# A change to a kernel

A Trainium2 kernel in Tile. Each change is traced through the code before it is run; then its result is given, and at the end why.

## The inputs

From the reference program:

~~~python
D_MODEL = 1024
BATCH = 1
SEQ = 512
DEPTH = 2
DEC_BATCH = 8
DEC_SEQ = 1
PAST_LEN = 4096
PAGE_SIZE = 128
N_MIXERS = 2
N_HGRN = (DEPTH + 1) // 2
N_POOL = DEPTH // 2
HGRN_EXPAND = 128
HGRN_HEADS = D_MODEL // HGRN_EXPAND
HGRN_DK = HGRN_EXPAND
HGRN_DV = D_MODEL // HGRN_HEADS
HGRN_KTOT = HGRN_HEADS * HGRN_DK
HGRN_VTOT = HGRN_HEADS * HGRN_DV
HGRN_CHUNK = 32
POOL_WINDOWS = (2, 4, 8, 16)
POOL_GROUPS = len(POOL_WINDOWS)
POOL_GW = D_MODEL // POOL_GROUPS
POOL_HIST = max(POOL_WINDOWS) - 1
D_FF = 4 * D_MODEL
EPS = 1e-6
kernel_name = "hgrn2_pool_interleaved_decode_step"
_drawn_inputs = setup_inputs
def setup_inputs(seed: int = 0) -> dict:
    key = jax.random.key(seed)
    ks = jax.random.split(key, 20)
    nrm = lambda k, shape, s: jax.random.normal(k, shape, jnp.float32) * s
    gain = lambda k, shape: 1.0 + nrm(k, shape, 0.05)
    return {
        "x_prompt": nrm(ks[0], (BATCH, SEQ, D_MODEL), 1.0),
        "x_sample": nrm(ks[1], (DEC_BATCH, DEC_SEQ, D_MODEL), 1.0),
        "state_hgrn": nrm(ks[2], (N_HGRN, DEC_BATCH, HGRN_HEADS, HGRN_DK, HGRN_DV), 0.5),
        "state_pool": nrm(ks[3], (N_POOL, DEC_BATCH, POOL_HIST, D_MODEL), 1.0),
        "hgrn_norm": gain(ks[4], (N_HGRN, D_MODEL)),
        "hgrn_w_in": nrm(ks[5], (N_HGRN, D_MODEL, 2 * HGRN_KTOT + 2 * HGRN_VTOT), D_MODEL ** -0.5),
        "hgrn_lb": nrm(ks[6], (N_HGRN + 1, HGRN_KTOT), 0.1),
        "hgrn_onorm": gain(ks[7], (N_HGRN, HGRN_VTOT)),
        "hgrn_w_out": nrm(ks[8], (N_HGRN, HGRN_VTOT, D_MODEL), HGRN_VTOT ** -0.5),
        "pool_norm": gain(ks[9], (N_POOL, D_MODEL)),
        "pool_w": nrm(ks[10], (N_POOL, POOL_GROUPS, POOL_GW, POOL_GW), POOL_GW ** -0.5),
        "pool_scale": gain(ks[11], (N_POOL, D_MODEL)),
        "mlp_norm": gain(ks[12], (DEPTH, D_MODEL)),
        "mlp_up": nrm(ks[13], (DEPTH, D_MODEL, D_FF), D_MODEL ** -0.5),
        "mlp_down": nrm(ks[14], (DEPTH, D_FF, D_MODEL), D_FF ** -0.5),
        "final_norm": gain(ks[15], (D_MODEL,)),
    }
def setup_inputs(seed=0):
    import zlib
    import numpy as np
    out = dict(_drawn_inputs(seed))
    spreads = {}
    factors = {}
    for name, (base, spread) in spreads.items():
        noise = np.random.default_rng([zlib.crc32(name.encode()), seed]).standard_normal(out[name].shape)
        drawn = base * np.exp(spread * noise) if base else spread * noise
        out[name] = __import__('jax').numpy.asarray(drawn.astype(out[name].dtype))
    for name, factor in factors.items():
        out[name] = (out[name] * factor).astype(out[name].dtype)
    return out
~~~

## The kernel

This version passes the check below.

~~~python
from contextlib import ExitStack
import numpy as np
import concourse.bass as bass
import concourse.tile as tile
from concourse import mybir
F32 = mybir.dt.float32
F32R = mybir.dt.float32r
U8 = mybir.dt.uint8
AF = mybir.ActivationFunctionType
ALU = mybir.AluOpType
PSUM = bass.MemoryType.PSUM
P = 128
D = 1024
NT = D // P
L = 512
NB = 8
T = L + NB
HT = T // 2
H = 8
NJ = L // P
NS = NB + 1
FF = 4096
NF = FF // P
G = 8
GATED = 5
AGAIN = 3
SOON = 3
SUMS = 2
SLOTS = 24
EXTRA = 2
DEPTH = 2
FIRST_STEPS = (5, 2, 1, 1, 2, 3, 2, 2)
STEPS, LAST_STEPS = (4, 2, 1, 1, 2, 2, 3, 2), (3, 2, 2, 1, 1, 1, 2, 1)
SAMPLE, LAST_SAMPLE = (6, 3, 4, 1, 1), (5, 2, 3, 0, 1)
STATE = (7, 4)
EARLY = 2
WARM = 14
HIST = 15
EPS = 1e-6
QS = float(P) ** -0.5
WINS = (2, 4, 8, 16)
V_HN, V_LB0, V_LB1, V_ON, V_PN, V_PS, V_M0, V_M1, V_FN = (8 * i for i in range(9))
K_ID = 0
K_INV = K_ID + P
K_END = K_INV + 4 * 16
LEVELS = (1, 4, 16)
M_LEV = {b: 384 * i for i, b in enumerate(LEVELS)}
M_END = 384 * 3
def _constants():
    n = np.zeros((P, K_END), np.float32)
    n[:, K_ID:K_ID + P] = np.eye(P)
    for i, w in enumerate(WINS):
        n[:, K_INV + 16 * i:K_INV + 16 * i + 16] = 1.0 / np.minimum(w, np.arange(16) + 1)
    m = np.zeros((P, M_END), np.float32)
    s = np.arange(P)
    for b in LEVELS:
        blk = P // (4 * b)
        one = np.zeros((P, blk, 6, b), np.float32)
        for k in range(blk):
            for i, run in enumerate((0, 1, 2, 0, 1, 0)):
                one[(s // (4 * b) == k) & (s // b % 4 == run), k, i, :] = 1
        one = one.reshape(P, 192)
        m[:, M_LEV[b]:M_LEV[b] + 384] = np.concatenate([one, one], 1)
    return n, m
def _order():
    mlp0 = 4 * H + NT
    n = 2 * G * (NF // G)
    pool = mlp0 + n
    mlp1 = pool + 2
    down = pool - NT
    out = [(i, False) for i in range(down + 2)]
    out += [(pool + c, None) for c in range(2)]
    out += [(i, False) for i in range(down + 2, pool)]
    out += [(i, True) for i in range(down, down + AGAIN)]
    out += [(mlp1 + m, m > 2) for m in range(G)]
    out += [(mlp1 + G + m, True) for m in range(SOON)]
    out += [(mlp1 + m, m % 2 == 0) for m in range(G)]
    out += [(i, False) for i in range(mlp1 + G + SOON, mlp1 + n)]
    return out
class _Mix:
    def __init__(self):
        self.now = 0
        self.sides = []
        self.running = False
    def spawn(self, steps, delay=0):
        self.sides.append([self.now + delay, steps])
        if not self.running:
            self._run()
    def tick(self):
        self.now += 1
        self._run()
    def _run(self):
        self.running = True
        for side in list(self.sides):
            while side[0] <= self.now:
                try:
                    side[0] = self.now + next(side[1])
                except StopIteration:
                    self.sides.remove(side)
                    break
        self.running = False
    def drain(self):
        while self.sides:
            self.tick()
def _kernel(ctx, tc, wall, xT, vec, kst, msk, s0, hist, y_o, sp_o, ss_o, pp_o, ps_o):
    nc = tc.nc
    ctx.enter_context(tc.manual_schedule(engines={mybir.EngineType.PE}))
    cp = ctx.enter_context(tc.tile_pool(name="const", bufs=1))
    rp = ctx.enter_context(tc.tile_pool(name="raw", bufs=3))
    sp = ctx.enter_context(tc.tile_pool(name="slots", bufs=SLOTS))
    pa = ctx.enter_context(tc.tile_pool(name="pa", bufs=2, space=PSUM))
    pr = ctx.enter_context(tc.tile_pool(name="pr", bufs=4, space=PSUM))
    mix = _Mix()
    taken = [0]
    extra = []
    lent = []
    def slot(shape, name):
        if extra and name in ("wh", "wl"):
            lent.append(extra.pop()(shape, F32R, name="wx", bufs=EXTRA))
            return lent[-1]
        taken[0] += 1
        assert taken[0] <= SLOTS, (name, taken)
        return sp.tile(shape, F32R, name=name, tag="s", bufs=SLOTS)
    def give(n):
        taken[0] -= n
    def free(w):
        for t in w:
            i = next((i for i, e in enumerate(lent) if e is t), None)
            if i is None:
                give(1)
            else:
                lent.pop(i)
                extra.append(mp.tile)
    def pair(name):
        t = slot([P, 2, T], name)
        return t[:, 0, :], t[:, 1, :]
    order = _order()
    raw, ahead, halved = [], [], [0]
    depth = [DEPTH]
    def load():
        if order:
            i, engine = order.pop(0)
            w = rp.tile([P, NT, P], F32, name="w")
            nc.sync.dma_start(w, wall[i].rearrange("p (k m) -> p k m", m=P))
            raw.append((w, engine))
    pool_w = []
    def split():
        w, engine = raw.pop(0)
        if engine is None:
            wh, wl = (pp.tile([P, NT, P], F32R, name=n, bufs=2) for n in ("poolwh", "poolwl"))
        else:
            wh, wl = slot([P, NT, P], "wh"), slot([P, NT, P], "wl")
        ks = slice(0, NT // 2), slice(NT // 2, NT)
        def low(wait):
            for k in ks:
                yield wait
                (nc.gpsimd if engine else nc.vector).tensor_tensor(wl[:, k], w[:, k], wh[:, k], op=ALU.subtract)
            halved[0] -= 1
        halved[0] += 1
        for k in ks:
            nc.scalar.copy(wh[:, k], w[:, k])
        mix.spawn(low(1 if mix.now > 16 and not engine and mix.now < 230 else 0))
        (pool_w if engine is None else ahead).append((wh, wl))
    def top_up():
        while raw and len(ahead) < depth[0] and taken[0] + 2 <= SLOTS + len(extra):
            split()
        while order and len(raw) < 2 and len(raw) + halved[0] < 3:
            load()
    def weights():
        while not ahead:
            split()
        got = ahead.pop(0)
        top_up()
        return got
    def tick():
        top_up()
        mix.tick()
    vt = cp.tile([P, 72], F32, name="vt")
    kt = cp.tile([P, K_END], F32, name="kt")
    x = cp.tile([P, NT, T], F32, name="x")
    ident = kt[:, K_ID:K_ID + P]
    nc.sync.dma_start(vt, vec)
    load()
    for i in range(NT):
        nc.sync.dma_start(x[:, i, :], xT[:, i, :])
    load()
    mean_w = cp.tile([P, P], F32, name="mean_w")
    nc.vector.memset(mean_w, 1.0 / D)
    head_w = cp.tile([P, P], F32, name="head_w")
    nc.vector.memset(head_w, 1.0 / P)
    eps_t = cp.tile([P, 1], F32, name="eps_t")
    nc.vector.memset(eps_t, EPS)
    lb = cp.tile([P, 8], F32, name="lb")
    lb1 = cp.tile([P, 8], F32, name="lb1")
    nlb1 = cp.tile([P, 8], F32, name="nlb1")
    lmax = cp.tile([P, 8], F32, name="lmax")
    le = cp.tile([P, 2, 8], F32, name="le")
    lsum = cp.tile([P, 8], F32, name="lsum")
    nc.vector.tensor_tensor(lmax, vt[:, V_LB0:V_LB0 + 8], vt[:, V_LB1:V_LB1 + 8], op=ALU.max)
    for i in range(2):
        nc.vector.tensor_tensor(le[:, i, :], vt[:, V_LB0 + 8 * i:V_LB0 + 8 * i + 8], lmax, op=ALU.subtract)
    nc.scalar.activation(le, le, AF.Exp)
    nc.scalar.activation(lmax[:, 0:1], eps_t, AF.Sqrt)
    nc.vector.tensor_tensor(lsum, le[:, 0, :], le[:, 1, :], op=ALU.add)
    nc.vector.reciprocal(lsum, lsum)
    nc.vector.tensor_tensor(lb, le[:, 0, :], lsum, op=ALU.mult)
    nc.vector.tensor_scalar(lb1, lb, -1.0, 1.0, op0=ALU.mult, op1=ALU.add)
    nc.vector.tensor_scalar(nlb1, lb1, -1.0, None, op0=ALU.mult)
    split()
    def halves(t):
        return t.rearrange("p (h n) -> p h n", h=2)
    def span(h):
        return slice(0, T) if h is None else slice(h * HT, (h + 1) * HT)
    def wide(t, h):
        return halves(t) if h is None else t[:, span(h)]
    def mm3(out, lhs, rhs, first, last):
        for n, (a, b) in enumerate(((0, 0), (0, 1), (1, 0))):
            for o, r in zip(out, rhs):
                nc.tensor.matmul(o, lhs[a], r[b], start=first and n == 0, stop=last and n == 2)
    def product(w, u, h=None):
        if h is None:
            acc = pa.tile([P, 2, 512], F32, name="acc")
            out, hs, step = [acc[:, 0, :HT], acc[:, 1, :HT]], (0, 1), 2
        else:
            acc = pr.tile([P, 512], F32, name="pr")
            out, hs, step = [acc[:, :HT]], (h,), 4
        for k in range(NT):
            mm3(out, [p[:, k, :] for p in w], [[p[:, span(i)] for p in u[k]] for i in hs], k == 0, k == NT - 1)
            if (k + 1) % step == 0:
                tick()
        return acc[:, :, :HT] if h is None else acc[:, :HT]
    def use(u, h=None):
        w = weights()
        acc = product(w, u, h)
        free(w)
        return acc
    def split_norm(u, i, g, h=None):
        gc = vt[:, g + i:g + i + 1]
        s = span(h)
        nc.scalar.activation(u[0][:, s], x[:, i, s], AF.Identity, scale=gc)
        nc.vector.scalar_tensor_tensor(u[1][:, s], x[:, i, s], gc, u[0][:, s], op0=ALU.mult, op1=ALU.subtract)
    def squares(state, pool, i, h=None, add_engine=None, apart=False):
        s = span(h)
        if "sum" not in state:
            state["sum"] = pool.tile([P, T], F32, name="sqs", bufs=SUMS)
            state["begun"] = set()
        new = not state["begun"] & ({h, None} if h is not None else {0, 1, None})
        state["begun"].add(h)
        sq = state["sum"] if new else pool.tile([P, T], F32, name="sq", bufs=2)
        nc.scalar.activation(sq[:, s], x[:, i, s], AF.Square)
        if apart:
            state["last"] = sq
        elif not new:
            (add_engine or nc.vector).tensor_tensor(state["sum"][:, s], state["sum"][:, s], sq[:, s], op=ALU.add)
    def rstd(r, state, pool, hs=(0, 1)):
        for h in hs:
            s = span(h)
            ps = pr.tile([P, 512], F32, name="pr")
            last = state.pop("last", None)
            nc.tensor.matmul(ps[:, :HT], mean_w, state["sum"][:, s], start=True, stop=last is None)
            if last is not None:
                nc.tensor.matmul(ps[:, :HT], mean_w, last[:, s], start=False, stop=True)
            t = pool.tile([P, HT], F32, name="Y" if pool is hp else "rs", bufs=5 if pool is hp else 2)
            nc.scalar.activation(t, ps[:, :HT], AF.Sqrt, bias=eps_t)
            nc.vector.reciprocal(r[:, s], t)
        yield 0
    hctx = ExitStack()
    hp = hctx.enter_context(tc.tile_pool(name="h", bufs=1))
    warm = hp.tile([P, NJ, P], F32, name="oT")[:, 0, :]
    nc.gpsimd.memset(warm, 0.0)
    ps = pr.tile([P, 512], F32, name="pr")
    for i in range(WARM):
        nc.tensor.matmul(ps[:, :P], warm, warm, start=True, stop=True)
    held = ExitStack()
    held.enter_context(tc.manual_schedule(engines={mybir.EngineType.PE, mybir.EngineType.DVE}))
    uin, parts = [], []
    with tc.manual_schedule(engines={mybir.EngineType.Activation}):
        for i in range(NT):
            uin.append(pair("u"))
            split_norm(uin[i], i, V_HN)
        split()
        for i, (n, b) in enumerate((("og", 1), ("z", 2), ("z", 2), ("sg", 2), ("sg", 2), ("f", 1), ("k", 1), ("gs", 1))):
            t = hp.tile([P, T], F32, name=n, bufs=b)
            parts.append(t)
            if i % 4 == 3:
                nc.vector.tensor_tensor(t, x[:, i, :], x[:, i, :], op=ALU.mult)
            else:
                nc.scalar.activation(t, x[:, i, :], AF.Square)
            if i % 2:
                nc.vector.tensor_tensor(t, t, parts[i - 1], op=ALU.add)
    load()
    mt = hp.tile([P, M_END], U8, name="mt")
    nc.sync.dma_start(kt, kst)
    for c in range(0, M_END, 384):
        mf = hp.tile([P, 384], F32, name="W", bufs=2)
        nc.sync.dma_start(mf, msk[:, c:c + 384])
        nc.gpsimd.tensor_copy(mt[:, c:c + 384], mf)
    v8 = cp.tile([P, H, NB], F32, name="v8")
    osm, gs8, og8, sq8 = (hp.tile([P, H, NS], F32, name=n) for n in ("osm", "gs8", "og8", "sq8"))
    A = hp.tile([P, NJ, P], F32, name="A")
    nc.gpsimd.memset(A, 0.0)
    half_w = hp.tile([P, NJ], F32, name="half_w")
    nc.gpsimd.memset(half_w, -0.5)
    ones = hp.tile([P, 1], F32, name="ones")
    nc.gpsimd.memset(ones, 1.0)
    on = [None] * H
    normed, came, whole = [], [], set()
    r1 = hp.tile([P, T], F32, name="r1")
    first = []
    def project():
        acc = first.pop(0) if first else [use(uin)]
        z = hp.tile([P, T], F32, name="z", bufs=2)
        for h, a in zip((None,) if len(acc) == 1 else (0, 1), acc):
            nc.vector.tensor_tensor(wide(z, h), a, wide(r1, h), op=ALU.mult)
        return z
    def gate_key(h, c):
        fz = early_z.pop(0) if early_z else project()
        sg = hp.tile([P, T], F32, name="sg", bufs=2)
        nc.scalar.activation(sg, fz, AF.Sigmoid)
        f = hp.tile([P, T], F32, name="f")
        nc.vector.tensor_scalar(f, sg, lb1[:, h:h + 1], lb[:, h:h + 1], op0=ALU.mult, op1=ALU.add)
        k = hp.tile([P, T], F32, name="k")
        nc.scalar.activation(k, sg, AF.Identity, scale=nlb1[:, h:h + 1], bias=lb1[:, h:h + 1])
        c.update(f=f, k=k, Y=[k], R=[f])
    def decay_keys(c):
        for b in LEVELS:
            n = L // b
            R = c["R"][-1]
            R2 = hp.tile([P, n // 2], F32, name=f"R{2 * b}")
            R4 = hp.tile([P, n // 4], F32, name=f"R{4 * b}", bufs=2)
            Y2 = hp.tile([P, L], F32, name="Y", bufs=5)
            nc.vector.tensor_tensor(R2, R[:, 0:n:2], R[:, 1:n:2], op=ALU.mult)
            decay(Y2, c["Y"][-1], R, b, 0)
            decay(Y2, Y2, R2, 2 * b, 0)
            nc.vector.tensor_tensor(R4, R2[:, 0::2], R2[:, 1::2], op=ALU.mult)
            c["Y"].append(Y2)
            c["R"].append(R4)
            yield 1
        R = c["R"][-1]
        Y2 = hp.tile([P, L], F32, name="Y", bufs=5)
        decay(Y2, c["Y"][-1], R, 64, 0)
        c["Y"].append(Y2)
        c["R128"] = hp.tile([P, NJ], F32, name="R128", bufs=2)
        nc.vector.tensor_tensor(c["R128"], R[:, 0::2], R[:, 1::2], op=ALU.mult)
    def runs(t, b, s=2):
        return t[:, :L].rearrange("p (k s b) -> p k s b", s=s, b=b)
    def times(out, a, R):
        nc.vector.tensor_tensor(out, a, R.unsqueeze(len(out.shape) - 1).broadcast_to(out.shape), op=ALU.mult)
    def decay(out, X, R, b, side):
        a, o = runs(X, b), runs(out, b)
        times(o[:, :, side, :], a[:, :, side, :], R[:, 1 - side:L // b:2])
        if X is not out:
            nc.scalar.copy(o[:, :, 1 - side, :], a[:, :, 1 - side, :])
    def query(c):
        qz = early_z.pop(0) if early_z else project()
        qg = hp.tile([P, T], F32, name="sg", bufs=2)
        nc.scalar.activation(qg, qz, AF.Sigmoid)
        q = c["q"] = hp.tile([P, 1 + T], F32, name="q", bufs=2)
        nc.gpsimd.memset(q[:, 0:1], 0.0)
        nc.vector.scalar_tensor_tensor(q[:, 1:], qz, QS, qg, op0=ALU.mult, op1=ALU.mult)
        c["X"], c["W"] = [q], []
        moving(c, 0)
    def moving(c, lev):
        b = LEVELS[lev]
        n = L // b
        R = c["R"][lev][:, :n].rearrange("p (k s) -> p k s", s=4)
        X = runs(c["X"][-1], b, 4)
        W = hp.tile([P, n // 4, 6, b], F32, name="W", bufs=2)
        X4 = hp.tile([P, L], F32, name="X", bufs=4)
        Xo = runs(X4, b, 4)
        nc.scalar.copy(W[:, :, 0:3, :], X[:, :, 1:4, :])
        times(W[:, :, 4, :], X[:, :, 3, :], R[:, :, 2])
        times(W[:, :, 3::2, :], W[:, :, 1::3, :], R[:, :, 1:2].broadcast_to([P, n // 4, 2]))
        nc.scalar.copy(Xo[:, :, 0, :], X[:, :, 0, :])
        times(Xo[:, :, 1, :], X[:, :, 1, :], R[:, :, 0])
        times(Xo[:, :, 2:4, :], W[:, :, 3::2, :], R[:, :, 0:1].broadcast_to([P, n // 4, 2]))
        c["X"].append(X4)
        c["W"].append(W)
    def level(c, lev):
        b = LEVELS[lev]
        Y = c["Y"][lev]
        Wf = c["W"][lev].rearrange("p k s b -> p (k s b)")
        Av = A.rearrange("p j (k s b) -> p (j k) s b", s=4, b=b)
        kk = L // b // 8
        mv = mt[:, M_LEV[b]:M_LEV[b] + 384].rearrange("p (k s b) -> p k s b", s=6, b=b)
        for jj in range(2):
            ps = pr.tile([P, 512], F32, name="pr")
            for j in range(2):
                t0 = jj * 2 + j
                nc.tensor.matmul(ps[:, j * 192:(j + 1) * 192], Y[:, t0 * P:(t0 + 1) * P], Wf[:, t0 * 192:(t0 + 1) * 192], start=True, stop=True)
            pv = ps[:, :384].rearrange("p (k s b) -> p k s b", s=6, b=b)
            s = 0
            for d in range(1, 4):
                n = 4 - d
                nc.vector.copy_predicated(
                    Av[:, jj * kk:(jj + 1) * kk, d:4, :].rearrange("p k s b -> p k (s b)"),
                    mv[:, :, s:s + n, :].rearrange("p k s b -> p k (s b)"),
                    pv[:, :, s:s + n, :].rearrange("p k s b -> p k (s b)"))
                s += n
    outs, gates = {}, {}
    def recurrence(h, c):
        d = FIRST_STEPS if h == 0 else STEPS if h < H - 1 else LAST_STEPS
        yield 1
        moving(c, 1)
        yield d[0] - 1
        level(c, 0)
        moving(c, 2)
        X128 = hp.tile([P, L], F32, name="X", bufs=4)
        decay(X128, c["X"][-1], c["R"][-1], 64, 1)
        yield d[1]
        level(c, 1)
        yield d[2]
        level(c, 2)
        yield d[3]
        v = c["v"]
        vps = pr.tile([P, NJ, P], F32, name="pr")
        for j in range(NJ):
            nc.tensor.transpose(vps[:, j, :], v[:, j * P:(j + 1) * P], ident)
        vT = hp.tile([P, NJ, P], F32, name="vT")
        nc.scalar.copy(vT, vps)
        kps = pr.tile([P, NJ, P], F32, name="pr")
        for j in range(NJ):
            nc.tensor.transpose(kps[:, j, :], c["Y"][-1][:, j * P:(j + 1) * P], ident)
        kT = hp.tile([P, NJ, P], F32, name="kT")
        nc.scalar.copy(kT, kps)
        yield d[4]
        ups = pr.tile([P, NJ, P], F32, name="pr")
        for j in range(NJ):
            nc.tensor.matmul(ups[:, j, :], kT[:, j, :], vT[:, j, :], start=True, stop=True)
        S = hp.tile([P, NJ, P], F32, name="S")
        nc.scalar.copy(S[:, 0, :], ups[:, 0, :])
        for j in range(1, NJ):
            nc.vector.scalar_tensor_tensor(S[:, j, :], S[:, j - 1, :], c["R128"][:, j:j + 1], ups[:, j, :], op0=ALU.mult, op1=ALU.add)
        nc.sync.dma_start(sp_o[:, h, :], S[:, NJ - 1, :])
        ps = pr.tile([P, 512], F32, name="pr")
        X, Y = c["X"][3], c["Y"][3]
        for j in range(NJ):
            nc.tensor.matmul(ps[:64, j * 64:(j + 1) * 64], Y[:, j * P:j * P + 64], X[:, j * P + 64:(j + 1) * P], start=True, stop=True)
        nc.scalar.copy(A[:64, :, 64:], ps[:64, :256].rearrange("p (j t) -> p j t", t=64))
        yield d[5]
        ops = pr.tile([P, NJ, P], F32, name="pr")
        for j in range(NJ):
            nc.tensor.matmul(ops[:, j, :], A[:, j, :], vT[:, j, :], start=True, stop=j == 0)
            if j:
                nc.tensor.matmul(ops[:, j, :], X128[:, j * P:(j + 1) * P], S[:, j - 1, :], start=False, stop=True)
        late_ps = pr.tile([P, 512], F32, name="pr")
        nc.tensor.matmul(late_ps[:, 0:1], S[:, NJ - 1, :], c["q"][:, L:L + 1], start=True, stop=True)
        ss = hp.tile([P, NJ], F32, name="ss", bufs=2)
        oT = hp.tile([P, NJ, P], F32, name="oT")
        for j in range(NJ):
            nc.scalar.activation(oT[:, j, :], ops[:, j, :], AF.Square, accum_out=ss[:, j:j + 1])
        ms = hp.tile([P, NJ], F32, name="ms", bufs=2)
        nc.gpsimd.tensor_scalar(ms, ss, 1.0 / P, EPS, op0=ALU.mult, op1=ALU.add)
        rs = hp.tile([P, NJ], F32, name="rs4", bufs=2)
        nc.gpsimd.tensor_tensor(rs, ms, half_w, op=ALU.pow)
        yield d[6]
        nc.vector.tensor_copy(osm[:, h, 0:1], late_ps[:, 0:1])
        came.append(h)
        if len(came) == 2 * H:
            mix.spawn(late())
        for j in range(NJ):
            nc.scalar.activation(oT[:, j, :], ops[:, j, :], AF.Identity, scale=rs[:, j:j + 1])
        yield d[7]
        ps = pr.tile([P, NJ, P], F32, name="pr")
        for j in range(NJ):
            nc.tensor.transpose(ps[:, j, :], oT[:, j, :], ident)
        o = hp.tile([P, L], F32, name="o", bufs=2)
        nc.scalar.copy(o, ps.rearrange("p j t -> p (j t)"))
        outs[h] = o
        gated(h)
    def samples(h, c):
        NH = NB // 2
        d = LAST_SAMPLE if h == H - 1 else SAMPLE
        st = [hp.tile([P, NH, P + 1], F32, name="st", bufs=2) for _ in range(2)]
        for a in range(2):
            nc.sync.dma_start(st[a][:, :, :P], s0[:, h, a * NH:(a + 1) * NH])
        f, k, q = c["f"][:, L:], c["k"][:, L:], c["q"][:, L + 1:]
        fkq = hp.tile([P, 4, NB], F32, name="fkq")
        nc.gpsimd.tensor_tensor(fkq[:, 0, :], k, q, op=ALU.mult)
        nc.gpsimd.tensor_tensor(fkq[:, 1, :], f, q, op=ALU.mult)
        nc.gpsimd.tensor_copy(fkq[:, 2, :], f)
        nc.gpsimd.tensor_copy(fkq[:, 3, :], k)
        yield d[0]
        ps = pr.tile([P, 512], F32, name="pr")
        nc.tensor.transpose(ps[:3 * NB, :P], fkq[:, 1:4, :].rearrange("p n b -> p (n b)"), ident)
        nc.tensor.matmul(ps[:3 * NB, P:P + 1], fkq[:, 0:3, :].rearrange("p n b -> p (n b)"), ones, start=True, stop=True)
        rows = hp.tile([3 * NB, P + 1], F32, name="rows")
        nc.scalar.copy(rows, ps[:3 * NB, :P + 1])
        dr = tc.dram_tile([3 * NB, P + 1], F32, name=f"rows{h}")
        nc.sync.dma_start(dr, rows)
        drs.append(dr)
        tq = []
        for a in range(2):
            t = hp.tile([P, NH, P + 1], F32, name="bc", bufs=2)
            nc.sync.dma_start(t, dr[a * NH:(a + 1) * NH, :].unsqueeze(0).broadcast_to([P, NH, P + 1]))
            tq.append(t)
        yield d[1]
        for a in range(2):
            nc.gpsimd.tensor_copy(st[a][:, :, P:P + 1], c["v"][:, L + a * NH:L + (a + 1) * NH].unsqueeze(2))
        nc.gpsimd.tensor_copy(v8[:, h, :], c["v"][:, L:])
        yield d[2]
        for a in range(2):
            nc.vector.tensor_tensor(tq[a], tq[a], st[a], op=ALU.mult)
            yield d[3]
        yield d[4]
        for a in range(2):
            nc.vector.reduce_sum(osm[:, h, 1 + a * NH:1 + (a + 1) * NH], tq[a], axis=mybir.AxisListType.X)
        came.append(h)
        if len(came) == 2 * H:
            mix.spawn(late())
    drs = []
    def new_states():
        NH = NB // 2
        for h in range(H):
            for a in range(2):
                b = slice(a * NH, (a + 1) * NH)
                st = sn.tile([P, NH, P], F32, name="st", bufs=2)
                nc.sync.dma_start(st, s0[:, h, b])
                tf, tk = (sn.tile([P, NH, P], F32, name="bc", bufs=4) for _ in range(2))
                for n, t in ((1, tf), (2, tk)):
                    nc.sync.dma_start(t, drs[h][n * NB + a * NH:n * NB + (a + 1) * NH, :P].unsqueeze(0).broadcast_to([P, NH, P]))
                yield STATE[0]
                nc.gpsimd.tensor_tensor(st, st, tf, op=ALU.mult)
                nc.gpsimd.tensor_tensor(tk, tk, v8[:, h, b].unsqueeze(2).broadcast_to([P, NH, P]), op=ALU.mult)
                nc.gpsimd.tensor_tensor(st, st, tk, op=ALU.add)
                yield STATE[1]
                nc.sync.dma_start(ss_o[:, h, b], st)
        states.clear()
    def late():
        nc.vector.tensor_tensor(sq8, osm, osm, op=ALU.mult)
        yield 1
        n = H * NS
        ps = pr.tile([P, 512], F32, name="pr")
        nc.tensor.matmul(ps[:n, 0:1], sq8.rearrange("p h n -> p (h n)"), head_w[:, 0:1], start=True, stop=True)
        nr = hp.tile([n, 1], F32, name="nr")
        nc.vector.tensor_scalar(nr, ps[:n, 0:1], EPS, None, op0=ALU.add)
        nc.gpsimd.tensor_tensor(nr, nr, half_w[:n, 0:1], op=ALU.pow)
        yield 2
        nd = hp.tile([n, n], F32, name="nd")
        nc.vector.tensor_scalar(nd, ident[:n, :n], nr, float(P), op0=ALU.mult, op1=ALU.mult)
        nps = pr.tile([P, H, NS], F32, name="pr")
        nc.tensor.matmul(nps.rearrange("p h n -> p (h n)"), head_w[:n, :], nd, start=True, stop=True)
        nc.vector.tensor_tensor(og8, osm, nps, op=ALU.mult)
        normed.append(True)
        late_out(range(H))
    def late_out(hs):
        hs = [h for h in hs if normed and on[h] and h not in whole]
        whole.update(hs)
        for h in hs:
            nc.vector.tensor_tensor(og8[:, h, :], og8[:, h, :], gs8[:, h, :], op=ALU.mult)
        for h in hs:
            nc.scalar.copy(on[h][0][:, L - 1:], og8[:, h, :])
        for h in hs:
            nc.vector.tensor_tensor(on[h][1][:, L - 1:], og8[:, h, :], on[h][0][:, L - 1:], op=ALU.subtract)
    def gate(h):
        gz = project()
        gs = hp.tile([P, T], F32, name="gs")
        nc.scalar.activation(gs, gz, AF.Sigmoid)
        def rest():
            yield 1
            nc.vector.tensor_scalar(gs8[:, h, :], gs[:, L - 1:], vt[:, V_ON + h:V_ON + h + 1], None, op0=ALU.mult)
            gates[h] = gs
            gated(h)
        mix.spawn(rest())
    def gated(h):
        if h in gates and h in outs:
            mix.spawn(output(h))
    def output(h):
        og = hp.tile([P, T], F32, name="og")
        s = slice(0, L - 1)
        nc.vector.scalar_tensor_tensor(og[:, s], outs[h][:, 1:], vt[:, V_ON + h:V_ON + h + 1], gates[h][:, s], op0=ALU.mult, op1=ALU.mult)
        on[h] = pair("on")
        nc.scalar.copy(on[h][0][:, s], og[:, s])
        yield 1
        nc.vector.tensor_tensor(on[h][1][:, s], og[:, s], on[h][0][:, s], op=ALU.subtract)
        late_out([h])
    means = [pr.tile([P, 512], F32, name="pr") for _ in range(2)]
    def mean(i):
        for h in range(2):
            nc.tensor.matmul(means[h][:, :HT], mean_w, parts[i][:, span(h)], start=i == 1, stop=i == NT - 1)
    def means_in():
        for i in range(1, NT - 2, 2):
            mean(i)
            yield 1
        mean(NT - 1)
        for h in range(2):
            t = hp.tile([P, HT], F32, name="Y", bufs=5)
            nc.scalar.activation(t, means[h][:, :HT], AF.Sqrt, bias=eps_t)
            nc.vector.reciprocal(r1[:, span(h)], t)
    mix.spawn(means_in(), 5)
    first = [[use(uin)], [use(uin)]]
    w = weights()
    first.append([product(w, uin, h) for h in range(2)])
    free(w)
    early_z = [project() for _ in range(3)]
    for h in range(H):
        c = {}
        gate_key(h, c)
        if h:
            mix.spawn(decay_keys(c))
            query(c)
        else:
            query(c)
            mix.spawn(decay_keys(c))
        mix.spawn(recurrence(h, c))
        mix.spawn(samples(h, c), 1)
        c["v"] = early_z.pop(0) if early_z else project()
        if h < GATED:
            gate(h)
    for h in range(GATED, H):
        gate(h)
    mix.drain()
    held.close()
    give(NT)
    hctx.close()
    np_ = ctx.enter_context(tc.tile_pool(name="norm", bufs=1))
    def new_r():
        return np_.tile([P, T], F32, name="r2", bufs=2)
    u = []
    state = {}
    early = [weights() for _ in range(EARLY)]
    for h in range(2):
        for m, w in enumerate(early):
            nc.vector.tensor_tensor(x[:, m, span(h)], x[:, m, span(h)], product(w, on, h), op=ALU.add)
    for w in early:
        free(w)
    for m in range(NT):
        if m >= EARLY:
            acc = use(on)
            nc.vector.tensor_tensor(halves(x[:, m, :]), halves(x[:, m, :]), acc, op=ALU.add)
        u.append(pair("u"))
        split_norm(u[m], m, V_M0)
        squares(state, np_, m)
    give(H)
    r = new_r()
    mix.spawn(rstd(r, state, np_), 3)
    mp = ctx.enter_context(tc.tile_pool(name="m", bufs=2))
    extra += [mp.tile] * EXTRA
    sctx, steady = ExitStack(), ExitStack()
    sn = sctx.enter_context(tc.tile_pool(name="states", bufs=1))
    states = [True]
    mix.spawn(new_states(), 8)
    steady.enter_context(tc.manual_schedule(engines={mybir.EngineType.SP}))
    def mlp(u, r, after, full, apart=False, before_last=None):
        for g in range(NF // G):
            if g == NF // G - 1 and before_last:
                before_last()
            a = []
            def up_part(m, h):
                acc = use(u, h)
                def rest():
                    s = span(h)
                    if len(a) == m:
                        a.append(pair("a"))
                    t = mp.tile([P, T], F32, name="t")
                    nc.vector.scalar_tensor_tensor(wide(t, h), acc, 0.0, wide(r, h), op0=ALU.max, op1=ALU.mult)
                    nc.scalar.activation(t[:, s], t[:, s], AF.Square)
                    nc.scalar.copy(a[m][0][:, s], t[:, s])
                    nc.vector.tensor_tensor(a[m][1][:, s], t[:, s], a[m][0][:, s], op=ALU.subtract)
                return rest
            def down_part(m, w, h):
                acc = product(w, a, h)
                xs = wide(x[:, m, :], h)
                nc.vector.tensor_tensor(xs, xs, acc, op=ALU.add)
            soon = []
            if g == 0 and apart:
                for h in range(2):
                    rest = None
                    for m in range(G):
                        then = up_part(m, h)
                        if rest:
                            rest()
                        rest = then
                    rest()
                    for m in range(SOON if h == 0 else 0):
                        soon.append(weights())
                        down_part(m, soon[m], 0)
            else:
                for m in range(G):
                    up_part(m, None)()
            last = g == NF // G - 1
            if last:
                give(NT)
            for m in range(full if last else NT):
                w = soon[m] if m < len(soon) else weights()
                down_part(m, w, 1 if m < len(soon) else None)
                free(w)
                if last:
                    after(m, None)
            if last:
                kept = {}
                for m in range(full, NT):
                    w = weights()
                    down_part(m, w, 0)
                    if m < AGAIN:
                        free(w)
                    else:
                        kept[m] = w
                    after(m, 0)
                depth[0] = 1
                for m in [*range(AGAIN, NT), *range(full, AGAIN)]:
                    w = kept[m] if m in kept else weights()
                    down_part(m, w, 1)
                    free(w)
                    after(m, 1)
                    if m == NT - 1:
                        depth[0] = DEPTH
            give(G)
    E = HIST + HT
    ht = rp.tile([P, NT, HIST, NB], F32, name="w")
    nc.sync.dma_start(ht, hist)
    hsum = cp.tile([P, NT, NB], F32, name="hsum")
    pp = pe = ph = None
    def open_pool():
        nonlocal pp, pe, ph
        assert not states
        steady.close()
        sctx.close()
        pp = ctx.enter_context(tc.tile_pool(name="pool", bufs=1))
        pe = pp.tile([P, NT, HIST + T], F32, name="pe")
        nc.gpsimd.memset(pe[:, :, :HIST], 0.0)
        ph = pp.tile([P, NT, NB], F32, name="ph")
    for gi, w in enumerate(WINS):
        nc.vector.reduce_sum(hsum[:, 2 * gi:2 * gi + 2], ht[:, 2 * gi:2 * gi + 2, HIST - w + 1:, :].rearrange("p t j b -> p t b j"), axis=mybir.AxisListType.X)
    r_p = new_r()
    state_p, state_m, state_f = {}, {}, {}
    u1, zs = [], {}
    def unpooled(i, h):
        zh = pp.tile([P, HT + NB], F32R, name="zh", bufs=4)
        zl = pp.tile([P, HT + NB], F32R, name="zl", bufs=4)
        gc = vt[:, V_PN + i:V_PN + i + 1]
        nc.scalar.activation(zh[:, :HT], x[:, i, span(h)], AF.Identity, scale=gc)
        nc.vector.scalar_tensor_tensor(zl[:, :HT], x[:, i, span(h)], gc, zh[:, :HT], op0=ALU.mult, op1=ALU.subtract)
        if h == 1:
            nc.scalar.copy(zh[:, HT:], hsum[:, i, :])
            nc.vector.tensor_tensor(zl[:, HT:], hsum[:, i, :], zh[:, HT:], op=ALU.subtract)
        zs[i, h] = zh, zl
    def mapped(gi, h):
        n = HT + NB * h
        w = pool_w[gi // 2]
        acc = pa.tile([P, 2, 512], F32, name="acc")
        for m in range(2):
            for k in range(2):
                c = gi % 2 * 4 + m * 2 + k
                mm3([acc[:, m, :n]], [p[:, c, :] for p in w], [[p[:, :n] for p in zs[2 * gi + k, h]]], k == 0, k == 1)
        for m in range(2):
            i = 2 * gi + m
            sc = vt[:, V_PS + i:V_PS + i + 1]
            nc.scalar.activation(pe[:, i, HIST + h * HT:HIST + (h + 1) * HT], acc[:, m, :HT], AF.Identity, scale=sc)
            if h == 1:
                nc.scalar.activation(ph[:, i, :], acc[:, m, HT:n], AF.Identity, scale=sc)
        yield 0
    def windows(gi, h, n):
        w = WINS[gi]
        ii = slice(2 * gi, 2 * gi + 2)
        pg = pe[:, ii, h * HT:h * HT + E]
        xg = x[:, ii, span(h)]
        (nc.vector if h else nc.gpsimd).tensor_tensor(pg[:, :, HIST:], pg[:, :, HIST:], r_p[:, span(h)].unsqueeze(1).broadcast_to([P, 2, HT]), op=ALU.mult)
        nc.gpsimd.tensor_tensor(xg, xg, pg[:, :, HIST:], op=ALU.subtract)
        hi = E if h == 0 else HIST + L - HT
        s, d, b = pg, 1, HIST - (w - 1)
        while d < w:
            b += d
            s2 = pp.tile([P, 2, E], F32, name="s", bufs=3)
            nc.vector.tensor_tensor(s2[:, :, b:hi], s[:, :, b:hi], s[:, :, b - d:hi - d], op=ALU.add)
            s, d = s2, 2 * d
        c = w if h == 0 else 0
        nc.vector.scalar_tensor_tensor(xg[:, :, c:hi - HIST], s[:, :, HIST + c:hi], 1.0 / w, xg[:, :, c:hi - HIST], op0=ALU.mult, op1=ALU.add)
        t = pp.tile([P, 2, 16], F32, name="few", bufs=2)
        if h == 0:
            inv = kt[:, K_INV + 16 * gi:K_INV + 16 * gi + w].unsqueeze(1).broadcast_to([P, 2, w])
            nc.vector.tensor_tensor(t[:, :, :w], s[:, :, HIST:HIST + w], inv, op=ALU.mult)
            nc.vector.tensor_tensor(xg[:, :, :w], xg[:, :, :w], t[:, :, :w], op=ALU.add)
        else:
            nc.vector.tensor_tensor(t[:, :, :NB], pg[:, :, hi:], ph[:, ii, :], op=ALU.add)
            nc.vector.scalar_tensor_tensor(xg[:, :, L - HT:], t[:, :, :NB], 1.0 / w, xg[:, :, L - HT:], op0=ALU.mult, op1=ALU.add)
        for i in (2 * gi, 2 * gi + 1):
            if h == 0:
                u1.append(pair("u"))
            split_norm(u1[i], i, V_M1, h)
            squares(state_m, np_, i, h, add_engine=nc.gpsimd if h == 0 or n < 2 else nc.vector)
    def pool_states():
        n = HIST + NB
        tok = pp.tile([P, NT, n], F32, name="tok")
        nc.gpsimd.tensor_tensor(tok, x[:, :, L - HIST:], r_p[:, L - HIST:].unsqueeze(1).broadcast_to([P, NT, n]), op=ALU.mult)
        nc.gpsimd.tensor_tensor(tok, tok, vt[:, V_PN:V_PN + NT].unsqueeze(2).broadcast_to([P, NT, n]), op=ALU.mult)
        nc.sync.dma_start(pp_o, tok[:, :, :HIST])
        nc.sync.dma_start(ps_o[:, :, :HIST - 1, :], hist[:, :, 1:, :])
        nc.sync.dma_start(ps_o[:, :, HIST - 1, :], tok[:, :, HIST:])
    def pool_half(h):
        yield from rstd(r_p, state_p, np_, (h,))
        if h == 1:
            pool_states()
        for n, gi in enumerate((0, 1, 2, 3) if h == 0 else (2, 3, 0, 1)):
            yield 1 if n == 0 else 2
            windows(gi, h, n)
        if h == 0:
            r_m.append(new_r())
        mix.spawn(rstd(r_m[0], state_m, np_, (h,)), 8 if h == 0 else 14)
    done = [set(), set()]
    def after_mlp0(m, h):
        squares(state_p, np_, m, h, add_engine=nc.gpsimd)
        unpooled(m, h)
        done[h].add(m)
        if m ^ 1 in done[h]:
            mix.spawn(mapped(m // 2, h), 4)
        if len(done[h]) == NT:
            mix.spawn(pool_half(h), 3)
    r_m = []
    mlp(u, r, after_mlp0, 0, before_last=open_pool)
    r_f = new_r()
    def final(h):
        yield from rstd(r_f, state_f, np_, (h,))
        for i in range(NT):
            if h == 0:
                yield 1
            y = pe[:, i, h * HT:(h + 1) * HT]
            engine = nc.gpsimd if h == 1 and i % 3 == 2 else nc.vector
            engine.tensor_tensor(y, y, r_f[:, span(h)], op=ALU.mult)
            if i % 2:
                nc.sync.dma_start(y_o[:, i - 1:i + 1, span(h)], pe[:, i - 1:i + 1, h * HT:(h + 1) * HT])
    def after_mlp1(m, h):
        squares(state_f, np_, m, h, apart=h == 1 and m == NT - 1)
        s = span(h)
        nc.scalar.activation(pe[:, m, s], x[:, m, s], AF.Identity, scale=vt[:, V_FN + m:V_FN + m + 1])
        if m == NT - 1:
            mix.spawn(final(h), 3 if h == 0 else 0)
    mlp(u1, r_m[0], after_mlp1, AGAIN, True)
    mix.drain()
def _chunks(w_in, w_out, up, down, pool):
    out = []
    def cols(w, c):
        return w[:, c * P:(c + 1) * P].reshape(-1, P, P).transpose(1, 0, 2)
    for h in range(H):
        for part in (1, 0, 2):
            out.append(cols(w_in, part * H + h))
        if h < GATED:
            out.append(cols(w_in, 3 * H + h))
    for h in range(GATED, H):
        out.append(cols(w_in, 3 * H + h))
    for m in range(NT):
        out.append(cols(w_out, m))
    for layer in range(2):
        for g in range(NF // G):
            for m in range(G):
                out.append(cols(up[layer], g * G + m))
            for m in range(NT):
                out.append(cols(down[layer][g * G * P:(g + 1) * G * P], m))
        if layer == 0:
            t = pool.reshape(4, 2, P, 2, P).transpose(0, 3, 1, 2, 4).reshape(2, 8, P, P)
            out += [c.transpose(1, 0, 2) for c in t]
    return np.stack([c.reshape(P, D) for c in out])
def _columns(v):
    return np.asarray(v).reshape(-1, NT, P).transpose(2, 0, 1).reshape(P, -1)
def kernel(x_prompt, x_sample, state_hgrn, state_pool, hgrn_norm, hgrn_w_in, hgrn_lb, hgrn_onorm,
           hgrn_w_out, pool_norm, pool_w, pool_scale, mlp_norm, mlp_up, mlp_down, final_norm):
    import concourse.bacc as bacc
    from concourse.bass_utils import run_bass_kernel_spmd
    a = np.asarray
    x = np.concatenate([a(x_prompt)[0], a(x_sample)[:, 0]], 0)
    kst, msk = _constants()
    ins = {
        "wall": _chunks(a(hgrn_w_in)[0], a(hgrn_w_out)[0], a(mlp_up), a(mlp_down), a(pool_w)[0]),
        "xT": x.T.reshape(NT, P, T).transpose(1, 0, 2),
        "vec": np.concatenate([_columns(v) for v in (hgrn_norm, hgrn_lb, hgrn_onorm, pool_norm, pool_scale, mlp_norm, final_norm)], 1),
        "kst": kst,
        "msk": msk,
        "s0": a(state_hgrn)[0].transpose(3, 1, 0, 2),
        "hist": a(state_pool)[0].transpose(2, 1, 0).reshape(NT, P, HIST, NB).transpose(1, 0, 2, 3),
    }
    outs = {
        "y_o": (P, NT, T),
        "sp_o": (P, H, P),
        "ss_o": (P, H, NB, P),
        "pp_o": (P, NT, HIST),
        "ps_o": (P, NT, HIST, NB),
    }
    nc = bacc.Bacc("TRN2", target_bir_lowering=False, num_devices=1)
    ins = {n: np.ascontiguousarray(v) for n, v in ins.items()}
    args = [nc.dram_tensor(n, v.shape, mybir.dt.from_np(v.dtype), kind="ExternalInput").ap() for n, v in ins.items()]
    args += [nc.dram_tensor(n, s, F32, kind="ExternalOutput").ap() for n, s in outs.items()]
    with tile.TileContext(nc, schedule_with_timeline_sim=True) as tc:
        with ExitStack() as ctx:
            _kernel(ctx, tc, *args)
    got = run_bass_kernel_spmd(nc, [ins], core_ids=[0]).results[0]
    y = got["y_o"].transpose(1, 0, 2).reshape(D, T).T
    sp = got["sp_o"].transpose(1, 0, 2)[None, None]
    ss = got["ss_o"].transpose(2, 1, 3, 0)[None]
    pp = got["pp_o"].transpose(2, 1, 0).reshape(1, 1, HIST, D)
    ps = got["ps_o"].transpose(3, 2, 1, 0).reshape(1, NB, HIST, D)
    return tuple(np.ascontiguousarray(v) for v in (y[None, :L], y[L:, None], sp, ss, pp, ps))
~~~

## The check

Each version is built for the chip and then run in the instruction-level simulator with its race detector on. The run must end, and the outputs must be finite and agree with the reference within bounds. A version can fail by a data race, a semaphore race, a deadlock, NaN or inf, wrong values, a read of memory that it has not written, or a refusal by the build. The simulator fills memory that was never written with NaN and refuses most reads of bytes that still belong to an earlier tile. Tile gives a tile its slot at its first write; tiles of one tag take their slots in the order in which the code first writes them, while other ready work may be reordered; a deadlock over slots is found when the kernel is built. The race detector takes semaphore waits and drains, with what follows from them, as order. Queue order serves between TensorE's matmuls and transposes, except in the row-tile case below; on another engine it does not order a compute instruction's write after an earlier compute instruction's read, whatever the distance. It also counts as data races, when nothing orders them, two engines on one PSUM bank and 32-partition quadrant, reads included; two matmuls from different row tiles of one tiling mode into one bank and quadrant; and two Pool instructions in which different Q7 cores both read or both write the same 16 partitions, the cores being counted from each operand's start partition. A wait on an engine's compute instruction covers its earlier compute instructions. Most reads of SBUF or PSUM bytes last written under another tensor's name are refused, padding included.

## Change 1, to the kernel above

~~~diff
--- before.py
+++ after.py
@@ -29,9 +29,9 @@
 SLOTS = 24
 EXTRA = 2
 DEPTH = 2
-FIRST_STEPS = (5, 2, 1, 1, 2, 3, 2, 2)
-STEPS, LAST_STEPS = (4, 2, 1, 1, 2, 2, 3, 2), (3, 2, 2, 1, 1, 1, 2, 1)
-SAMPLE, LAST_SAMPLE = (6, 3, 4, 1, 1), (5, 2, 3, 0, 1)
+FIRST_STEPS = (6, 2, 2, 2, 2, 2, 3, 2)
+STEPS, NEXT_STEPS, LAST_STEPS = (6, 2, 2, 2, 2, 2, 3, 2), (5, 2, 1, 1, 2, 2, 3, 2), (3, 2, 2, 1, 1, 1, 2, 1)
+SAMPLE, LAST_SAMPLE = (4, 4, 4, 1, 1), (5, 2, 3, 0, 1)
 STATE = (7, 4)
 EARLY = 2
 WARM = 14
@@ -260,7 +260,7 @@
             nc.tensor.matmul(ps[:, :HT], mean_w, state["sum"][:, s], start=True, stop=last is None)
             if last is not None:
                 nc.tensor.matmul(ps[:, :HT], mean_w, last[:, s], start=False, stop=True)
-            t = pool.tile([P, HT], F32, name="Y" if pool is hp else "rs", bufs=5 if pool is hp else 2)
+            t = pool.tile([P, HT], F32, name="Y" if pool is hp else "rs", bufs=6 if pool is hp else 2)
             nc.scalar.activation(t, ps[:, :HT], AF.Sqrt, bias=eps_t)
             nc.vector.reciprocal(r[:, s], t)
         yield 0
@@ -279,7 +279,7 @@
             uin.append(pair("u"))
             split_norm(uin[i], i, V_HN)
         split()
-        for i, (n, b) in enumerate((("og", 1), ("z", 2), ("z", 2), ("sg", 2), ("sg", 2), ("f", 1), ("k", 1), ("gs", 1))):
+        for i, (n, b) in enumerate((("og", 1), ("z", 3), ("z", 3), ("sg", 2), ("sg", 2), ("f", 1), ("k", 1), ("gs", 1))):
             t = hp.tile([P, T], F32, name=n, bufs=b)
             parts.append(t)
             if i % 4 == 3:
@@ -309,7 +309,7 @@
     first = []
     def project():
         acc = first.pop(0) if first else [use(uin)]
-        z = hp.tile([P, T], F32, name="z", bufs=2)
+        z = hp.tile([P, T], F32, name="z", bufs=3)
         for h, a in zip((None,) if len(acc) == 1 else (0, 1), acc):
             nc.vector.tensor_tensor(wide(z, h), a, wide(r1, h), op=ALU.mult)
         return z
@@ -328,7 +328,7 @@
             R = c["R"][-1]
             R2 = hp.tile([P, n // 2], F32, name=f"R{2 * b}")
             R4 = hp.tile([P, n // 4], F32, name=f"R{4 * b}", bufs=2)
-            Y2 = hp.tile([P, L], F32, name="Y", bufs=5)
+            Y2 = hp.tile([P, L], F32, name="Y", bufs=6)
             nc.vector.tensor_tensor(R2, R[:, 0:n:2], R[:, 1:n:2], op=ALU.mult)
             decay(Y2, c["Y"][-1], R, b, 0)
             decay(Y2, Y2, R2, 2 * b, 0)
@@ -337,7 +337,7 @@
             c["R"].append(R4)
             yield 1
         R = c["R"][-1]
-        Y2 = hp.tile([P, L], F32, name="Y", bufs=5)
+        Y2 = hp.tile([P, L], F32, name="Y", bufs=6)
         decay(Y2, c["Y"][-1], R, 64, 0)
         c["Y"].append(Y2)
         c["R128"] = hp.tile([P, NJ], F32, name="R128", bufs=2)
@@ -399,7 +399,7 @@
                 s += n
     outs, gates = {}, {}
     def recurrence(h, c):
-        d = FIRST_STEPS if h == 0 else STEPS if h < H - 1 else LAST_STEPS
+        d = FIRST_STEPS if h == 0 else STEPS if h < H - 2 else NEXT_STEPS if h < H - 1 else LAST_STEPS
         yield 1
         moving(c, 1)
         yield d[0] - 1
@@ -584,7 +584,7 @@
             yield 1
         mean(NT - 1)
         for h in range(2):
-            t = hp.tile([P, HT], F32, name="Y", bufs=5)
+            t = hp.tile([P, HT], F32, name="Y", bufs=6)
             nc.scalar.activation(t, means[h][:, :HT], AF.Sqrt, bias=eps_t)
             nc.vector.reciprocal(r1[:, span(h)], t)
     mix.spawn(means_in(), 5)
~~~

### Trace

1. The diff, hunk by hunk.
 - Constants: `FIRST_STEPS`, `STEPS` and `SAMPLE` change, and `NEXT_STEPS` is new. These set emission ticks only.
 - `rstd`: tag "Y" goes from 5 to 6 bufs, on the `pool is hp` arm.
 - `parts` loop: tag "z" goes from 2 to 3 bufs.
 - `project`: "z" goes to 3 bufs.
 - `decay_keys`, two lines: "Y" goes to 6.
 - `recurrence`: picks `NEXT_STEPS` for h=6.
 - `means_in`: "Y" goes to 6.
 No shape, operand, PSUM pool or semaphore line changes.

2. Space. Growth is 2080 (z) + 2048 (Y) = 4128 bytes per partition.
 - const: 288+768+16640+512+512+32+128+64+32+256+256 = 19488.
 - raw: 3×4096 = 12288. Slots: 24×4160 = 99840. Together with const: 131616.
 - "h" pool:
   - oT 2048, og 2080, z 6240, sg 4160, f/k/gs 6240, mt 1152, W 6144
   - four [8,9] tiles 1152, A 2048, half_w and ones 64, r1 2080
   - R tags 1024+256+64+1024+256+64, Y 12288, R128 64, q 4224, X 8192
   - vT/kT/S 6144, ss/ms/rs4 192, o 4096, st 4160, fkq 128, rows 544, bc 4160, nr and nd 320
   - total 80608.
 The whole is 212224. The Trainium skill's SBUF page gives about 208 KiB usable, or about 212,800. It fits with about 600 bytes left, so the margin is thin but positive on these lines.

3. Tick base. `product` with h None ticks when `(k + 1) % 2 == 0`, so 4 ticks per weight. Head 0 takes f, q and v from `early_z`, so no tick passes before `mix.spawn(recurrence(0, c))`. Call that tick 0. Then:
 - gate(0) covers 1-4
 - head 1: f 5-8, q 9-12, v 13-16, gate 17-20
 - spawn ticks S: S_0=0, S_1=12, S_2=28, S_3=44, S_4=60, S_5=76, S_6=88, S_7=100.

4. Recurrence offsets from S, new (6,2,2,2,2,2,3,2): level 0 at +6, level 1 at +8, level 2 at +10, v and k transposes at +12, `ups` at +14, `ops` at +16, scaling at +19, final transposes and `gated(h)` at +21. Previously head 0 was +5, 7, 8, 9, 11, 14, 16, 18.

5. Do the six Y buffers suffice? Head 0 writes Y at ticks 0-3, and head 1 at 8-11. The seventh tile (tick 10) needs the first one, whose last reader is level 1 at 8. The eighth (tick 11) needs the second, read by level 2 at 10. Heads 5 and 6 have the same 12-tick spacing: head 6 writes from S_5+8, with the same gaps. This closes.

6. Do the z buffers suffice? v0 is read by samples at 9 and transposed at 12. The third z after it is q1, whose `tensor_tensor` is emitted after tick 12. For head 5, v5 is transposed at 88 and v6 is written after 92. g7 at 116 follows v7's readers at 108 and 109. This closes.

7. X, W, q and k.
 - W2 at +6 follows `level(c, 0)` in the same resume, so W0's readers are emitted first.
 - k (one buffer) is last read at +6, and the next k comes at +8 at the earliest.
 - X128 is read at +16, and the next X128 is at S'+6, at least +18, except for head 6, where it is tick 93, and head 5's reader is at 92. For head 7 it is tick 103, and head 6's reader is at 101.
 - q is last read at +16, and its second successor comes at +24 or later.
 All close.

8. PSUM: `late_ps` lives from +16 to +19. For head 0 the sample tile of head 1 comes at 17 and two level 0 tiles at 18. That makes four tiles in "pr" with 4 bufs, and the next allocation is at 20, after the `osm` copy. For head 5, the tick-19 copy is emitted before head 6's level 1, since recurrence(5) stands earlier in `sides`. Slots: 8 `uin` + 8 `on` + 6 weight halves = 22 of 24. Both close.

9. gs. `gs = hp.tile([P, T], F32, name="gs")` has one buffer. gates[0] is written after tick 4 and is read by `output(0)`:
 `nc.vector.scalar_tensor_tensor(og[:, s], outs[h][:, 1:], ..., gates[h][:, s], ...)`.
 Is that emitted before gs of head 1? gate(1)'s `nc.scalar.activation(gs, gz, AF.Sigmoid)` is emitted after tick 20. Head 0 reaches `gated(0)` at tick 21. Before the change it reached it at 18, ahead of tick 20. So the old tile's last reader now comes after the new tile's first write.

10. Is that only a stall? The emission on VectorE decides, because `held` keeps PE and DVE in code order. gate(1) spawns `rest()` after tick 20; it yields 1 and is due at 21. At tick 21 `_run` walks `list(self.sides)`, a snapshot. recurrence(0) calls `mix.spawn(output(0))` while `running` is True, so output(0) is only appended and first runs at tick 22. `rest()` for head 1 is in the snapshot and emits `nc.vector.tensor_scalar(gs8[:, h, :], gs[:, L - 1:], ...)` at tick 21. VectorE order is therefore: read gs(1), then read gs(0).

11. The cycle: the VectorE read of gs(1) waits for the ScalarE sigmoid into gs(1). That sigmoid waits for the single gs slot. The slot is released only after output(0)'s VectorE read of gs(0), which stands behind the first read in the fixed VectorE order. ScalarE being free to reorder does not help, and no second buffer exists.

12. Other heads: output(1) runs at 12+21+1 = 34, before gate(2) after 36, and heads 2 to 4 keep the same spacing. Heads 5 to 7 gate at 108, 112 and 116: output(5) follows at 110, and output(6) at 114 precedes the gs write after 116. o5 (97) is read before o7 is written at 113. Only head 0 is hit, because its S_1 is 12 rather than 16 ticks later.

13. Weighing: the enlarged tags hold and space fits narrowly. The one-buffer gs tag is overrun at heads 0 and 1, certain on every schedule that respects VectorE code order. The forecast is a slot deadlock found at the build.

Verdict before the run: it deadlocks (chance of passing: 4 in 100).

### Result

The version deadlocked.

~~~text
DeadlockException: Deadlock detected!
Tile q_1687 (needed by I-1688, InstMemset from kernel.py::359) is waiting for a slot of tag 'q' (without tag= or offset=, a tile's tag is its name) of pool 'h' (bufs=2); all of that tag's slots are held by q_1250, q_772.
Tile st_1288 (needed by I-1290, InstDMACopy from kernel.py::476) is waiting for a slot of tag 'st' (without tag= or offset=, a tile's tag is its name) of pool 'h' (bufs=2); all of that tag's slots are held by st_811, st_812.
Tile w_1131 (needed by I-1132, InstDMACopy from kernel.py::144) is waiting for a slot of tag 'w' (without tag= or offset=, a tile's tag is its name) of pool 'raw' (bufs=3); all of that tag's slots are held by w_1016, w_787, w_904.
Tile gs_1010 (needed by I-1011, InstActivation from kernel.py::558) is waiting for a slot of tag 'gs' (without tag= or offset=, a tile's tag is its name) of pool 'h' (bufs=1); all of that tag's slots are held by gs_537.
If the tiles on a line above must be live at the same time, raise bufs= for their tag or give some of them another tag.
  line 882, in kernel: with tile.TileContext(nc, schedule_with_timeline_sim=True) as tc:
~~~

## Trying a fix

Steps 9 to 11 found it: `gs_1010`, head 1's gate, waits for the one `gs` slot, held by `gs_537`, head 0's gate. The new `FIRST_STEPS`, summing to 21, sets it off. A repair must emit output(0) before gate(1)'s write; a second buffer exceeds the roughly 600 bytes left.

~~~diff
--- before.py
+++ after.py
@@ -30,5 +30,5 @@
 EXTRA = 2
 DEPTH = 2
-FIRST_STEPS = (6, 2, 2, 2, 2, 2, 3, 2)
+FIRST_STEPS = (6, 2, 1, 1, 2, 2, 3, 2)
 STEPS, NEXT_STEPS, LAST_STEPS = (6, 2, 2, 2, 2, 2, 3, 2), (5, 2, 1, 1, 2, 2, 3, 2), (3, 2, 2, 1, 1, 1, 2, 1)
 SAMPLE, LAST_SAMPLE = (4, 4, 4, 1, 1), (5, 2, 3, 0, 1)
~~~

Head 0 now reaches `gated(0)` at tick 19, so output(0) reads `gs` at tick 20, before gate(1) writes it. Its levels move to 6, 8 and 9, the transposes to 10, and `late_ps` lives from 14 to 17; Y, X, W, z and PSUM still close. Space is unchanged. The remaining risks are the margin of about 600 bytes and a race or second deadlock that the first one hid. Chance of passing: 85 in 100.

The patched version passed the check.

The pass confirms the cause for the check: the patch restores the missing order, and the version was not run on a chip. It gives up one tick each before head 0's level 2 and transposes. "A repair must emit output(0) before gate(1)'s write" is too strong: the VectorE read needs only to stand ahead of the one in `rest()`, so a longer `yield 1` there is another, untested place.

## Why change 1 failed

With one slot for the tag and VectorE held in code order, the old gate tile's last VectorE read has to stand ahead of the new tile's first. The rule comes from `held`, the single `gs` buffer and the message. The passing kernel's tuple summed to 18, which put `output(0)` at tick 19, ahead of gate(1)'s Sigmoid. The repair cures that order and silences nothing.

On a chip. The build stops while the instructions are being ordered, so no program exists and nothing reaches a chip.

The trace in hindsight. The forecast was right and by the true cause. Steps 9 to 11 decided it. One number is false and one count is short, both harmlessly: step 6 says "v7's readers at 108 and 109". Both are at 108, the transpose at 100+3+2+2+1 and the sample copy at 101+5+2; `g7` at 116 still follows. Step 8's four tiles leave out `ops`, which ScalarE reads again at +19; ScalarE is not held in code order and that read needs nothing that VectorE emits after +16, so its slot can come free. The space total recounts to 212224, and the patched version keeps the enlarged z and Y tags, so its pass settles the thin margin of step 2 and bears out the buffer counts of steps 5 and 6 for heads 1 to 7. For head 0 it does not test them all, since the patch puts level 2 at tick 9 and the v transposes at tick 10 instead of 10 and 12; those two rest on the count alone. No second fault showed.

To carry over. When delays of interleaved generators change while an engine is held in code order, recount for every tag whether that engine's uses of an earlier tile that must end for a slot to come free are emitted before its first instruction that waits, directly or through other engines, for the new tile, including the extra tick of a spawn made inside a running pass and the first iteration with its shorter spacing.
